# A change to a kernel

A Trainium2 kernel in Tile for eight cores. Each change is traced through the code before it is run; then its result is given, and at the end why.

## The inputs

From the reference program:

~~~python
D_MODEL = 2048
BATCH = 1
SEQ = 256
DEPTH = 1
CHUNK = 64
HEAD_DIM = 64
A_Q_HEADS = D_MODEL // 2 // HEAD_DIM
A_KV_HEADS = A_Q_HEADS // 8
A_GROUP = A_Q_HEADS // A_KV_HEADS
A_WINDOW = 128
A_WINDOW_CHUNKS = A_WINDOW // CHUNK
B_HEADS = D_MODEL // 2 // HEAD_DIM
B_LEFT_CHUNKS = 8
B_REL_CLIP = 256
T5_BUCKETS = 32
T5_MAX_DIST = 128
D_FF = -(-8 * D_MODEL // (3 * 256)) * 256
A_QW = A_Q_HEADS * HEAD_DIM
A_KVW = A_KV_HEADS * HEAD_DIM
B_W = B_HEADS * HEAD_DIM
IN_COLS = A_QW + 2 * A_KVW + 3 * B_W + 2 * D_MODEL
EPS = 1e-6
NEG = -1e30
kernel_name = 'hybrid_swa_sink_chunk_relbias_block'
_drawn_inputs = setup_float32
def setup_float32(seed: int = 0) -> dict:
    key = jax.random.key(0)
    ks = jax.random.split(key, 17)
    def nrm(k, shape, scale):
        return jax.random.normal(k, shape, jnp.float32) * scale
    return {
        'x': nrm(ks[0], (BATCH, SEQ, D_MODEL), 1.0),
        'norm_mix_g': 1.0 + nrm(ks[1], (DEPTH, D_MODEL), 0.02),
        'w_in': nrm(ks[2], (DEPTH, D_MODEL, IN_COLS), D_MODEL ** -0.5),
        'q_norm_a': 1.0 + nrm(ks[3], (DEPTH, HEAD_DIM), 0.02),
        'k_norm_a': 1.0 + nrm(ks[4], (DEPTH, HEAD_DIM), 0.02),
        'sink_a': nrm(ks[5], (DEPTH, A_Q_HEADS), 1.0),
        't5_bias': nrm(ks[6], (T5_BUCKETS, A_Q_HEADS), 0.3),
        'q_norm_b': 1.0 + nrm(ks[7], (DEPTH, HEAD_DIM), 0.02),
        'k_norm_b': 1.0 + nrm(ks[8], (DEPTH, HEAD_DIM), 0.02),
        'rel_bias_b': nrm(ks[9], (DEPTH, B_HEADS, 2 * B_REL_CLIP + 1), 0.3),
        'w_branch_a': nrm(ks[10], (DEPTH, A_QW, D_MODEL), A_QW ** -0.5),
        'w_branch_b': nrm(ks[11], (DEPTH, B_W, D_MODEL), B_W ** -0.5),
        'w_out': nrm(ks[12], (DEPTH, D_MODEL, D_MODEL), D_MODEL ** -0.5),
        'norm_ffn_g': 1.0 + nrm(ks[13], (DEPTH, D_MODEL), 0.02),
        'w_ffn_gate': nrm(ks[14], (DEPTH, D_MODEL, D_FF), D_MODEL ** -0.5),
        'w_ffn_up': nrm(ks[15], (DEPTH, D_MODEL, D_FF), D_MODEL ** -0.5),
        'w_ffn_down': nrm(ks[16], (DEPTH, D_FF, D_MODEL), D_FF ** -0.5),
    }
def setup_float32(seed=0):
    import zlib
    import numpy as np
    out = dict(_drawn_inputs(seed))
    spreads = {}
    factors = {'norm_mix_g': 8.0,
     'q_norm_a': 8.0,
     'k_norm_a': 8.0,
     'sink_a': 8.0,
     'q_norm_b': 8.0,
     'k_norm_b': 8.0,
     'norm_ffn_g': 3.788}
    for name, (base, spread) in spreads.items():
        noise = np.random.default_rng([zlib.crc32(name.encode()), seed]).standard_normal(out[name].shape)
        drawn = base * np.exp(spread * noise) if base else spread * noise
        out[name] = __import__('jax').numpy.asarray(drawn.astype(out[name].dtype))
    for name, factor in factors.items():
        out[name] = (out[name] * factor).astype(out[name].dtype)
    return out
def setup_inputs():
    return {k: jnp.asarray(v).astype(jnp.bfloat16) for k, v in setup_float32(0).items()}
~~~

## The kernel

This version passes the check below.

~~~python
import ml_dtypes
import numpy as np
import concourse.bass as bass
from concourse import mybir
AX = ("core_a", "core_b", "hbm")
BF = mybir.dt.bfloat16
F16 = mybir.dt.float16
F32 = mybir.dt.float32
I32 = mybir.dt.int32
ALU = mybir.AluOpType
ACT = mybir.ActivationFunctionType
XY = mybir.AxisListType
ET = mybir.EngineType
EPS = 1e-6
NEG = -1e30
def input_shard_spec():
    return {
        "w_branch_a": (None, None, AX),
        "w_branch_b": (None, None, AX),
        "w_out": (None, None, AX),
        "w_ffn_gate": (None, None, AX),
        "w_ffn_up": (None, None, AX),
        "w_ffn_down": (None, None, AX),
        "norm_ffn_g": (None, AX),
    }
def _bucket_onehot():
    rel = np.arange(-256, 128)
    nb, max_exact = 16, 8
    ret = (rel > 0).astype(np.int32) * nb
    n = np.abs(rel)
    large = max_exact + (
        np.log(np.maximum(n, 1) / max_exact) / np.log(128 / max_exact) * (nb - max_exact)
    ).astype(np.int32)
    large = np.minimum(large, nb - 1)
    b = ret + np.where(n < max_exact, n, large)
    return (b[None, :] == np.arange(32)[:, None]).astype(ml_dtypes.bfloat16)
def _masks():
    m = np.zeros((2, 128, 256), np.float32)
    m[0, :64, 192:] = NEG
    m[1, :64, 192:] = NEG
    m[1, :64, :64] = NEG
    m[1, 64:, :128] = NEG
    return m[:, ::-1].astype(ml_dtypes.bfloat16)
def kernel(tc, ins, outs):
    nc = tc.nc
    PE, DVE, AC, PL, SP = nc.tensor, nc.vector, nc.scalar, nc.gpsimd, nc.sync
    G = [list(range(8))]
    out = outs[0]
    eye = np.eye(128, dtype=np.float32)
    c_ident = nc.inline_tensor(
        np.concatenate([eye, eye[::-1]], 1).astype(ml_dtypes.bfloat16), name="c_ident"
    )
    c_onehot = nc.inline_tensor(_bucket_onehot(), name="c_onehot")
    c_masks = nc.inline_tensor(_masks(), name="c_masks")
    fl = np.zeros((8, 2), np.float32)
    fl[:4, 0] = 1.0
    fl[4:, 1] = 1.0
    c_flags = nc.inline_tensor(fl, name="c_flags")
    e_dram = nc.dram_tensor("e_dram", [4, 384], BF)
    def ids(e):
        pid = e.partition_id()
        a = pid // 4
        g = pid % 4
        return pid, a, g
    def within(v, lo, hi):
        return nc.s_assert_within(
            v, lo, hi,
            skip_runtime_bounds_check_because="one of the two terms is always zero: pid // 4 is 0 or 1",
        )
    sp_pid, sp_a, sp_g = ids(SP)
    offq = 1280 + sp_g * 256 - sp_a * 1280
    offk = (1 - sp_a) * (1280 + sp_g * 256) + 1024
    offv = (1 - sp_a) * (2304 + sp_g * 256) + 1024
    dv_pid, dv_a, dv_g = ids(DVE)
    pl_pid, pl_a, pl_g = ids(PL)
    win = ins["w_in"][0].rearrange("(k p) n -> p k n", p=128)
    x = ins["x"][0].rearrange("(t p) d -> p t d", p=128)
    sb = tc.sbuf_pool(name="sb", bufs=1)
    tmp = tc.sbuf_pool(name="tmp", bufs=2)
    ps = tc.psum_pool(name="ps", bufs=1)
    with sb as sb, tmp as tmp, ps as ps, tc.manual_schedule(engines={ET.PE, ET.SP, ET.DVE, ET.Activation}):
        def bank(tag="acc", dt=F32, shape=None, bufs=None):
            return ps.tile(
                shape or [128, 512], dt, tag=tag, name=tag,
                bufs=bufs or {"acc": 4, "tp": 2, "pd": 2}[tag],
            )
        oT_all = sb.tile([128, 8, 2, 256], BF, name="oT_all")
        mT_all = sb.tile([128, 2, 8, 2, 128], BF, name="mT_all")
        hT_all = sb.tile([128, 2, 8, 2, 128], BF, name="hT_all")
        ss_all = sb.tile([128, 8, 2], F32, name="ss_all")
        act_all = sb.tile([128, 5, 8, 256], BF, name="act_all")
        acth_all = sb.tile([128, 9, 256], BF, name="acth_all")
        out_all = sb.tile([128, 2, 8, 256], BF, name="out_all")
        shared = [oT_all, mT_all, hT_all, ss_all, act_all, acth_all, out_all]
        zt = sb.tile([128, 256], BF, name="zt")
        DVE.memset(zt[:], 0.0)
        wz = bank()
        for i in range(13):
            PE.matmul(wz[:, 0:256], zt[:, 0:128], zt[:], start=True, stop=True)
        onesb = sb.tile([128, 1], BF, name="onesb")
        DVE.memset(onesb[:], 1.0)
        warm = sb.tile([128, 1], F32, name="warm")
        DVE.memset(warm[:], 0.0)
        ident2 = sb.tile([128, 256], BF, name="ident2")
        xs = sb.tile([128, 2, 2048], BF, name="xs", tag="xs")
        def load_x(j, e=SP):
            e.dma_start(
                out=xs[:, :, j * 512 : (j + 1) * 512], in_=x[:, :, j * 512 : (j + 1) * 512]
            )
        load_x(0, AC)
        AC.dma_start(out=ident2[:], in_=c_ident[:, :])
        ident = ident2[:, 0:128]
        flip = ident2[:, 128:256]
        par = sb.tile([16, 128], BF, name="par")
        AC.dma_start(out=par[:], in_=ins["norm_mix_g"][0].rearrange("(k p) -> k p", p=128))
        load_x(1, AC)
        AC.activation(warm[:], warm[:], ACT.Sqrt)
        wqkv = sb.tile([128, 3, 16, 256], BF, name="wqkv", tag="wqkv")
        def load_sec(s, off, k, n=4):
            return SP.dma_start(
                out=wqkv[:, s, k : k + n, :], in_=win[:, k : k + n, bass.ds(off, 256)]
            )
        load_sec(0, offk, 0)
        load_x(2)
        load_sec(0, offk, 4)
        load_x(3)
        load_sec(0, offk, 8)
        load_sec(0, offk, 12)
        for k in range(0, 16, 4):
            load_sec(1, offq, k)
        load_sec(2, offv, 0)
        load_sec(2, offv, 4)
        flags = sb.tile([128, 2], F32, name="flags")
        PL.dma_start(
            out=flags[:], in_=c_flags[bass.ds(pl_pid, 1), :].partition_broadcast(128)
        )
        t5s = sb.tile([32, 4], BF, name="t5s")
        PL.dma_start(out=t5s[:], in_=ins["t5_bias"][:, bass.ds(pl_g * 4, 4)])
        rbs = sb.tile([4, 384], BF, name="rbs")
        PL.dma_start(out=rbs[:], in_=ins["rel_bias_b"][0, bass.ds(pl_g * 4, 4), 0:384])
        oneh = sb.tile([32, 384], BF, name="oneh")
        PL.dma_start(out=oneh[:], in_=c_onehot[:, :])
        par2 = sb.tile([6, 128], BF, name="par2")
        for i, n in enumerate(("q_norm_a", "k_norm_a", "q_norm_b", "k_norm_b")):
            src = ins[n][0:1, :]
            dup = bass.AP(src.tensor, src.offset, [[64, 1], [0, 2], [1, 64]])
            PL.dma_start(
                out=par2[2 + i : 3 + i, :].rearrange("o (r d) -> o r d", r=2), in_=dup
            )
        PL.dma_start(out=par2[0:2, :], in_=ins["norm_ffn_g"][0].rearrange("(k p) -> k p", p=128))
        hds, kos, vos = [], [], []
        for j in range(4):
            hds.append(DVE.snap(within((1 - dv_a) * j + dv_a * (dv_g // 2), 0, 3)))
            kos.append(DVE.snap(within((1 - dv_a) * (64 * j) + dv_a * (dv_g // 2) * 64, 0, 192)))
            vos.append(
                PL.snap(within((1 - pl_a) * (64 * j) + pl_a * (128 + (pl_g // 2) * 64), 0, 192))
            )
        touch = sb.tile([128, 8], BF, name="touch")
        DVE.tensor_copy(touch[:], zt[:, bass.ds(kos[0], 8)])
        tp = bank("tp", BF, [128, 1024])
        PE.transpose(tp[:, 0:16], par[:, :], ident[0:16, 0:16])
        prm = sb.tile([128, 16], F32, name="prm")
        DVE.tensor_copy(prm[:], tp[:, 0:16])
        xT = sb.tile([128, 16, 256], F16, name="xT", tag="xT")
        ssx = sb.tile([128, 2, 4], F32, name="ssx")
        prmb = prm[:].rearrange("p (k o) -> p k o", o=1)
        def xgroup(q):
            tp = bank(("tp", "pd", "pd", "tp")[q % 4], BF, [128, 1024])
            for i in range(2):
                k = 2 * q + i
                for t in range(2):
                    PE.transpose(
                        tp[:, i * 256 + t * 128 : i * 256 + t * 128 + 128],
                        xs[:, t, k * 128 : (k + 1) * 128], ident,
                    )
            if q % 2 == 0:
                DVE.tensor_tensor(
                    xT[:, 2 * q : 2 * q + 2, :],
                    tp[:, 0:512].rearrange("p (k r) -> p k r", k=2),
                    prmb[:, 2 * q : 2 * q + 2, :].to_broadcast([128, 2, 256]), ALU.mult,
                )
            else:
                for i in range(2):
                    k = 2 * q + i
                    AC.activation(
                        xT[:, k, :], tp[:, i * 256 : (i + 1) * 256], ACT.Copy, scale=prm[:, k : k + 1]
                    )
        def rsqrt(dst, z, n):
            y = dst
            DVE.tensor_scalar(
                y.bitcast(I32), z.bitcast(I32), -0.5, float(0x5F3759DF), ALU.mult, ALU.add
            )
            for _ in range(2):
                a = tmp.tile([128, n], F32, name="nwt", tag="nwt%d" % n)
                DVE.tensor_mul(a[:], y, y)
                DVE.scalar_tensor_tensor(a[:], a[:], -0.5, z, ALU.mult, ALU.mult)
                DVE.scalar_tensor_tensor(y, a[:], 1.5, y, ALU.add, ALU.mult)
        def sect(s):
            p = bank()
            def part(k0, k1):
                for k in range(k0, k1):
                    for t in range(2):
                        PE.matmul(
                            p[:, t * 256 : (t + 1) * 256], xT[:, k, t * 128 : (t + 1) * 128],
                            wqkv[:, s, k, :], start=(k == 0 and t == 0), stop=(k == 15),
                            skip_group_check=True,
                        )
            return p, part
        def rnorm(p, z, r):
            sq = tmp.tile([128, 512], BF, name="sq")
            AC.activation(sq[:], p[:], ACT.Square)
            ssq = tmp.tile([128, 2, 4], F32, name="ssq")
            DVE.reduce_sum(ssq[:], sq[:].rearrange("p (t h d) -> p t h d", t=2, h=4), XY.X)
            DVE.scalar_tensor_tensor(
                z[:, 0:8].rearrange("p (t h) -> p t h", t=2), ssq[:], 1.0 / 64,
                epsx[:].rearrange("p (t o) -> p t o", o=1).to_broadcast([128, 2, 4]),
                ALU.mult, ALU.add,
            )
            AC.activation(r[:], z[:], ACT.Sqrt)
            DVE.reciprocal(r[:], r[:])
            return r[:, 0:8].rearrange("p (t h) -> p t h", t=2)
        onesh = sb.tile([128, 128], BF, name="onesh")
        PL.memset(onesh[:], 1.0)
        def diag2(r, nm):
            hi = sb.tile([128, 2], BF, name="hi" + nm)
            lo = sb.tile([128, 2], F32, name="lo" + nm)
            hf = sb.tile([128, 2], F32, name="hf" + nm)
            DVE.tensor_copy(hi[:], r)
            DVE.tensor_copy(hf[:], hi[:])
            DVE.tensor_sub(lo[:], r, hf[:])
            d = sb.tile([128, 2, 2, 128], BF, name="dg" + nm)
            for t in range(2):
                AC.activation(d[:, t, 0, :], ident, ACT.Copy, scale=hf[:, t : t + 1])
                AC.activation(d[:, t, 1, :], ident, ACT.Copy, scale=lo[:, t : t + 1])
            return d
        def row_bcast(p, d):
            for t in range(2):
                for i in range(2):
                    PE.matmul(
                        p[:, t * 128 : (t + 1) * 128], onesh[:], d[:, t, i, :],
                        start=(i == 0), stop=(i == 1),
                    )
        def transposed(src, nm):
            tp = bank("tp", F16, [128, 1024])
            for c in range(2):
                for t in range(2):
                    PE.transpose(
                        tp[:, c * 256 + t * 128 : c * 256 + (t + 1) * 128],
                        src[:, t, c * 128 : (c + 1) * 128], identh[:],
                    )
            o = sb.tile([128, 2, 256], F16, name=nm)
            v = tp[:, 0:512].rearrange("p (c r) -> p c r", c=2)
            return o, v
        def square(j):
            for t in range(2):
                junk = tmp.tile([128, 512], BF, name="junk", tag="junk%d" % t)
                xj = xs[:, t, j * 512 : (j + 1) * 512]
                if t == 0:
                    AC.activation(junk[:], xj, ACT.Square, accum_out=ssx[:, t, j : j + 1])
                else:
                    DVE.scalar_tensor_tensor(
                        junk[:], xj, 1.0, xj, ALU.mult, ALU.mult, accum_out=ssx[:, t, j : j + 1]
                    )
        pk, kpart = sect(0)
        for q in range(4):
            xgroup(q)
        kpart(0, 4)
        square(0)
        xgroup(4)
        xgroup(5)
        square(1)
        kpart(4, 8)
        xgroup(6)
        xgroup(7)
        kpart(8, 12)
        t5f = sb.tile([32, 4], BF, name="t5f")
        PL.tensor_scalar(t5f[:], t5s[:], flags[0:32, 1:2], None, ALU.mult)
        selb = sb.tile([4, 4], BF, name="selb")
        PL.tensor_scalar(selb[:], ident[0:4, 0:4], flags[0:4, 0:1], None, ALU.mult)
        ep = bank()
        PE.matmul(ep[0:4, 0:384], t5f[:], oneh[:], start=True, stop=False)
        PE.matmul(ep[0:4, 0:384], selb[:], rbs[:], start=False, stop=True)
        es = sb.tile([4, 384], BF, name="es")
        square(2)
        AC.copy(es[:], ep[0:4, 0:384])
        square(3)
        SP.dma_start(out=e_dram[:, :], in_=es[:])
        maskt = sb.tile([128, 256], BF, name="maskt")
        SP.dma_start(
            out=maskt[:],
            in_=c_masks[bass.ds(sp_a, 1), :, :].rearrange("o p c -> (o p) c"),
        )
        sinkb = sb.tile([128, 4], BF, name="sinkb")
        SP.dma_start(
            out=sinkb[:], in_=ins["sink_a"][0:1, bass.ds(sp_g * 4, 4)].partition_broadcast(128)
        )
        load_sec(2, offv, 8)
        load_sec(2, offv, 12)
        ub = sb.tile([128, 4, 257], BF, name="ub")
        SP.dma_start(
            out=ub[:, :, 0:256], in_=bass.AP(e_dram, 1, [[1, 128], [384, 4], [1, 256]])
        )
        wg = sb.tile([128, 2, 16, 256], BF, name="wg", tag="wg")
        for s in range(2):
            off = 4352 + 2048 * s + sp_pid * 256
            for k in range(0, 16, 8):
                SP.dma_start(out=wg[:, s, k : k + 8, :], in_=win[:, k : k + 8, bass.ds(off, 256)])
        xres = sb.tile([128, 2, 256], BF, name="xres")
        PL.tensor_copy(xres[:], xs[:, :, bass.ds(PL.snap(pl_pid * 256), 256)])
        wbr = sb.tile([128, 16, 256], BF, name="wbr")
        for i, n in enumerate(("w_branch_b", "w_branch_a")):
            SP.dma_start(
                out=wbr[:, i * 8 : i * 8 + 8, :],
                in_=ins[n][0].rearrange("(k p) n -> p k n", p=128),
            )
        kpart(12, 16)
        identh = sb.tile([128, 128], F16, name="identh")
        PL.tensor_copy(identh[:], ident)
        msx = sb.tile([128, 2], F32, name="msx")
        DVE.reduce_sum(msx[:], ssx[:], XY.X)
        zk = sb.tile([128, 10], F32, name="zk")
        rk10 = sb.tile([128, 10], F32, name="rk10")
        zx, rx = zk[:, 8:10], rk10[:, 8:10]
        DVE.tensor_scalar(zx, msx[:], 1.0 / 2048, EPS, ALU.mult, ALU.add)
        epsx = sb.tile([128, 2], F32, name="epsx")
        DVE.tensor_scalar(epsx[:], zx, EPS, None, ALU.mult)
        twoI = sb.tile([128, 128], BF, name="twoI")
        PL.tensor_scalar(twoI[:], ident, 2.0, None, ALU.mult)
        negb = sb.tile([128, 1], F32, name="negb")
        PL.tensor_scalar(negb[:], flags[:, 0:1], NEG, None, ALU.mult)
        PL.tensor_scalar(
            ub[:, :, 256:257].rearrange("p j o -> p (j o)"), sinkb[:], flags[:, 1:2], negb[:, 0:1],
            ALU.mult, ALU.add,
        )
        for j in range(4):
            PL.tensor_tensor(ub[:, j, 0:256], ub[:, j, 0:256], maskt[:], ALU.add)
        pq, qpart = sect(1)
        qpart(0, 4)
        qpart(4, 8)
        tp = bank("tp", BF, [128, 1024])
        PE.transpose(tp[:, 0:6], par2[:, :], ident[0:6, 0:6])
        rk = rnorm(pk, zk, rk10)
        prm2 = sb.tile([128, 6], F32, name="prm2")
        prm2_tp = tp
        ksel = sb.tile([128, 2, 4, 64], F16, name="ksel")
        pkv = pk[:].rearrange("p (t n) -> p t n", t=2)
        for j in range(4):
            DVE.tensor_tensor(
                ksel[:, :, j, :], pkv[:, :, bass.ds(kos[j], 64)],
                rk[:, :, bass.ds(hds[j], 1)].to_broadcast([128, 2, 64]), ALU.mult,
            )
        DVE.tensor_copy(prm2[:], prm2_tp[:, 0:6])
        gq = sb.tile([128, 4], F32, name="gq")
        PL.tensor_scalar(gq[:, 0:1], prm2[:, 2:3], 0.125, prm2[:, 3:4], ALU.mult, ALU.mult)
        PL.tensor_scalar(gq[:, 1:2], prm2[:, 4:5], 0.125, prm2[:, 5:6], ALU.mult, ALU.mult)
        PL.tensor_tensor(gq[:, 2:3], gq[:, 0:1], flags[:, 1:2], ALU.mult)
        PL.tensor_scalar(
            gq[:, 3:4], gq[:, 1:2], flags[:, 0:1], gq[:, 2:3], ALU.mult, ALU.add
        )
        gf = sb.tile([128, 2], F32, name="gf")
        PL.tensor_scalar(gf[:], prm2[:, 0:2], 0.5, None, ALU.mult)
        qpart(8, 16)
        pv, vpart = sect(2)
        vpart(0, 2)
        kT, kTp = transposed(ksel[:].rearrange("p t h d -> p t (h d)"), "kT")
        zq = sb.tile([128, 8], F32, name="zq")
        rq8 = sb.tile([128, 8], F32, name="rq8")
        rnorm(pq, zq, rq8)
        AC.copy(kT[:], kTp)
        AC.activation(warm[:], warm[:], ACT.Exp)
        qn = sb.tile([128, 8, 64], F16, name="qn")
        DVE.tensor_tensor(
            qn[:], pq[:].rearrange("p (a d) -> p a d", d=64),
            rq8[:].rearrange("p (h o) -> p h o", o=1).to_broadcast([128, 8, 64]), ALU.mult,
        )
        dgx = diag2(rx, "x")
        vpart(2, 11)
        qT_fin = transposed(qn[:].rearrange("p (t h) d -> p t (h d)", t=2), "qT")
        psS = []
        for j in range(4):
            p = bank("acc" if j < 2 else "pd")
            PE.matmul(p[:, 0:129], flip, ub[:, j, 128:257], start=True, stop=False, skip_group_check=True)
            PE.matmul(p[:, 129:386], flip, ub[:, j, :], start=False, stop=False, skip_group_check=True)
            psS.append(p)
        qT, qTp = qT_fin
        DVE.tensor_scalar(qT[:], qTp, gq[:, 3:4], None, ALU.mult)
        for j in range(4):
            p = psS[j]
            b0, c = (j % 2) * 64, j // 2
            q_, k_ = qT[b0 : b0 + 64, c, :], kT[b0 : b0 + 64, c, :]
            PE.matmul(p[:, 0:128], q_[:, 0:128], k_[:, 0:128], start=False, stop=True, skip_group_check=True)
            PE.matmul(p[:, 129:385], q_[:, 128:256], k_, start=False, stop=True, skip_group_check=True)
        vpart(11, 16)
        P, ls = [], []
        vn = sb.tile([128, 2, 256], BF, name="vn")
        vsel = sb.tile([128, 2, 4, 64], BF, name="vsel")
        def values():
            for t in range(2):
                DVE.tensor_scalar(
                    vn[:, t, :], pv[:, t * 256 : (t + 1) * 256], rx[:, t : t + 1], None, ALU.mult
                )
            for j in range(4):
                PL.tensor_copy(vsel[:, :, j, :], vn[:, :, bass.ds(vos[j], 64)])
        def soft1(j):
            p = psS[j]
            nm = tmp.tile([128, 2], F32, name="nm", bufs=4)
            DVE.reduce_max(nm[:, 1:2], p[:, 129:386], XY.X, negate=True)
            DVE.reduce_max(nm[:, 0:1], p[:, 0:129], XY.X, negate=True)
            pt = sb.tile([128, 386], BF, name="P%d" % j)
            l = tmp.tile([128, 2], F32, name="l", bufs=4)
            AC.activation(pt[:, 0:129], p[:, 0:129], ACT.Exp, bias=nm[:, 0:1], accum_out=l[:, 0:1])
            AC.activation(pt[:, 129:386], p[:, 129:386], ACT.Exp, bias=nm[:, 1:2], accum_out=l[:, 1:2])
            P.append(pt)
            ls.append(l)
        def soft2(j):
            pt, l = P[j], ls[j]
            ri = tmp.tile([128, 2], F32, name="ri", bufs=4)
            DVE.reciprocal(ri[:], l[:])
            DVE.tensor_scalar(pt[:, 0:128], pt[:, 0:128], ri[:, 0:1], None, ALU.mult)
            DVE.tensor_scalar(pt[:, 129:385], pt[:, 129:385], ri[:, 1:2], None, ALU.mult)
        th = sb.tile([128, 2, 2, 2, 128], F32, name="th", tag="th")
        Rx = sb.tile([128, 256], F32, name="Rx")
        def gates(r):
            p = bank()
            def part(n0, n1):
                for n in range(n0, n1):
                    g, k = n // 16, n % 16
                    s_, m = g // 2, g % 2
                    PE.matmul(
                        p[:, g * 128 : (g + 1) * 128], wg[:, s_, k, m * 128 : (m + 1) * 128],
                        xT[:, k, r * 128 : (r + 1) * 128], start=(k == 0), stop=(k == 15),
                    )
            def fin():
                v = th[:, r].rearrange("p s m r -> p (s m) r")
                DVE.tensor_tensor(
                    v, p[:].rearrange("p (g r) -> p g r", g=4),
                    Rx[:, r * 128 : (r + 1) * 128].rearrange("p (o r) -> p o r", o=1).to_broadcast([128, 4, 128]),
                    ALU.mult,
                )
                AC.activation(v, v, ACT.Tanh, scale=0.5)
            return part, fin
        PT = []
        def ptrans(j, on_act=False):
            tp = bank("tp", BF, [128, 1024])
            for i, o in enumerate((0, 129, 257)):
                PE.transpose(tp[:, i * 128 : (i + 1) * 128], P[j][:, o : o + 128], ident)
            o = sb.tile([128, 384], BF, name="PT%d" % j)
            (AC.copy if on_act else DVE.tensor_copy)(o[:], tp[:, 0:384])
            PT.append(o)
        oT = sb.tile([128, 2, 256], BF, name="oT")
        def attnv(c):
            po = bank("pd")
            for jj in range(2):
                j = 2 * c + jj
                o_ = po[jj * 64 : jj * 64 + 64, :]
                PE.matmul(o_[:, 0:128], vsel[:, 0, j, :], PT[j][:, 0:128], start=True, stop=True)
                PE.matmul(o_[:, 128:256], vsel[:, 0, j, :], PT[j][:, 128:256], start=True, stop=False)
                PE.matmul(o_[:, 128:256], vsel[:, 1, j, :], PT[j][:, 256:384], start=False, stop=True)
            return AC.copy(oT[:, c, :], po[:, 0:256])
        cc_cm = tc.collective(
            replica_groups=G, shared_outs=[t[:] for t in shared], sems=24
        )
        with cc_cm as cc:
            nsem = [0]
            def bcast(dst, src, pat):
                s = cc.sems[nsem[0]]
                nsem[0] += 1
                n = cc.remote_dma_broadcast_einops(dst, src, remote_sem=s, repeat=pat)
                cc.wait_inc(s, n, acquire=[dst])
            for j in range(4):
                soft1(j)
            g0, f0 = gates(0)
            g1, f1 = gates(1)
            soft2(0)
            values()
            soft2(1)
            g0(0, 22)
            ptrans(0)
            g0(22, 32)
            pr = bank()
            row_bcast(pr, dgx)
            AC.copy(Rx[:], pr[:, 0:256])
            ptrans(1)
            g0(32, 40)
            soft2(2)
            soft2(3)
            o_done0 = attnv(0)
            bcast(oT_all[:, :, 0, :], oT[:, 0, :], "R p r -> S p R r")
            ptrans(2, True)
            g0(40, 46)
            ptrans(3, True)
            g0(46, 54)
            o_done = attnv(1)
            bcast(oT_all[:, :, 1, :], oT[:, 1, :], "R p r -> S p R r")
            g0(54, 64)
            f0()
            def after(dma, inst):
                tc.add_manual_dep(
                    dma.ins, inst.ins.name,
                    mybir.DependencyInfo(mybir.DependencyClass.Sync, mybir.DependencyReason.DATA),
                    reason="exchange goes into the DMA queues before the later weights",
                )
            wo = sb.tile([128, 16, 256], BF, name="wo", tag="xs")
            wor = ins["w_out"][0].rearrange("(k p) n -> p k n", p=128)
            gr = ins["w_ffn_gate"][0].rearrange("(k p) n -> p k n", p=128)
            ur = ins["w_ffn_up"][0].rearrange("(k p) n -> p k n", p=128)
            wgt0 = sb.tile([128, 16, 256], BF, name="wgt0")
            wmid = sb.tile([128, 16, 768], BF, name="wmid")
            wup1 = sb.tile([128, 16, 384], BF, name="wup1", tag="wg")
            def load_wo(k):
                return SP.dma_start(out=wo[:, k : k + 4, :], in_=wor[:, k : k + 4, :])
            def load_wgt0(k):
                return SP.dma_start(out=wgt0[:, k : k + 4, :], in_=gr[:, k : k + 4, 0:256])
            def load_gb(k, n=2):
                return SP.dma_start(out=wmid[:, k : k + n, 320:768], in_=gr[:, k : k + n, 256:704])
            load_wo(0)
            after(load_wo(4), o_done)
            load_wo(8)
            load_wo(12)
            load_wgt0(0)
            mT = sb.tile([128, 2, 2, 128], BF, name="mT")
            pba = [None, None]
            def br(r, which, lo, c, first, last):
                p = pba[r][which]
                for m in range(2):
                    for i in range(4):
                        PE.matmul(
                            p[:, m * 128 : (m + 1) * 128],
                            wbr[:, (lo + i) * 2 + c, m * 128 : (m + 1) * 128],
                            oT_all[:, lo + i, c, r * 128 : (r + 1) * 128],
                            start=(first and m == 0 and i == 0), stop=(last and i == 3),
                            skip_group_check=True,
                        )
            def br_half(r, m):
                p = bank()
                for w in range(2):
                    for n in range(8):
                        c, i = n // 4, n % 4
                        PE.matmul(
                            p[:, w * 128 : (w + 1) * 128],
                            wbr[:, (4 * w + i) * 2 + c, m * 128 : (m + 1) * 128],
                            oT_all[:, 4 * w + i, c, r * 128 : (r + 1) * 128],
                            start=(w == 0 and n == 0), stop=(n == 7), skip_group_check=True,
                        )
                return p
            def merge_half(r, m, p):
                ta = tmp.tile([128, 128], F32, name="tah")
                tb = tmp.tile([128, 128], F32, name="tbh")
                DVE.scalar_tensor_tensor(tb[:], th[:, r, 1, m], 1.0, p[:, 0:128], ALU.add, ALU.mult)
                DVE.scalar_tensor_tensor(ta[:], th[:, r, 0, m], 1.0, p[:, 128:256], ALU.add, ALU.mult)
                d = DVE.tensor_add(mT[:, r, m], ta[:], tb[:])
                bcast(mT_all[:, r, :, m, :], mT[:, r, m], "R p r -> S p R r")
                return d
            def merge(r):
                pb, pa = pba[r]
                tb = tmp.tile([128, 2, 128], F32, name="tb")
                ta = tmp.tile([128, 2, 128], F32, name="ta")
                va, vb = [q[:, 0:256].rearrange("p (m r) -> p m r", m=2) for q in (pa, pb)]
                DVE.scalar_tensor_tensor(tb[:], th[:, r, 1], 1.0, vb, ALU.add, ALU.mult)
                DVE.scalar_tensor_tensor(ta[:], th[:, r, 0], 1.0, va, ALU.add, ALU.mult)
                d = DVE.tensor_add(mT[:, r], ta[:], tb[:])
                bcast(mT_all[:, r], mT[:, r], "R p m r -> S p R m r")
                return d
            pba[0] = (bank(), bank())
            br(0, 0, 0, 0, True, False)
            br(0, 1, 4, 0, True, False)
            g1(0, 13)
            br(0, 0, 0, 1, False, True)
            br(0, 1, 4, 1, False, True)
            m_done = merge(0)
            after(load_wgt0(4), m_done)
            load_wgt0(8)
            load_wgt0(12)
            load_gb(0)
            g1(13, 64)
            f1()
            for m in range(2):
                m_done = merge_half(1, m, br_half(1, m))
            after(load_gb(2), m_done)
            hg = sb.tile([128, 2, 2, 128], BF, name="hg")
            hhi = sb.tile([128, 2, 2, 128], BF, name="hhi")
            hlo = sb.tile([128, 2, 2, 128], BF, name="hlo")
            sqh = sb.tile([128, 2, 2, 128], BF, name="sqh")
            ph = [[bank("tp", F32, [128, 512]), bank()], [bank("tp", F32, [128, 512]), bank()]]
            pds = [bank("pd"), bank("pd")]
            def resid(r):
                for m in range(2):
                    for i, h_ in enumerate((hhi, hlo)):
                        PE.matmul(
                            pds[r][:, m * 128 : (m + 1) * 128], h_[:, r, m, :], ident,
                            start=(i == 0 and m == 0), stop=False, skip_group_check=True,
                        )
            for r in range(2):
                for m in range(2):
                    PE.matmul(
                        ph[r][m][:, 0:128], xres[:, r, m * 128 : (m + 1) * 128], twoI[:],
                        start=True, stop=False, skip_group_check=True,
                    )
            for r in range(2):
                for m in range(2):
                    p = ph[r][m][:, 0:128]
                    for n in range(16):
                        c, half = n % 8, n // 8
                        PE.matmul(
                            p, wo[:, c * 2 + half, m * 128 : (m + 1) * 128],
                            mT_all[:, r, c, half, :], start=False, stop=(n == 15),
                            skip_group_check=True,
                        )
                    h_done = DVE.tensor_scalar(hg[:, r, m], p, gf[:, m : m + 1], None, ALU.mult)
                    bcast(hT_all[:, r, :, m, :], hg[:, r, m], "R p r -> S p R r")
                    AC.activation(sqh[:, r, m], p, ACT.Square, scale=0.5)
                    AC.copy(hhi[:, r, m], p)
                    DVE.tensor_sub(hlo[:, r, m], p, hhi[:, r, m])
                if r == 0:
                    after(load_gb(4), h_done)
                    load_gb(6)
                else:
                    after(load_gb(8), h_done)
                    load_gb(10)
            resid(0)
            wd = sb.tile([128, 44, 256], BF, name="wd", tag="wqkv")
            wdf = ins["w_ffn_down"][0].rearrange("(c r) n -> c r n", r=704)
            def load_wd(i):
                r0 = i * 128 if i < 2 else i * 128 + 64
                return SP.dma_start(
                    out=wd[:, i * 8 : i * 8 + 8, :],
                    in_=wdf[:, r0 : r0 + 128].rearrange("c p n -> p c n"),
                )
            def load_wdh():
                for par_ in range(2):
                    SP.dma_start(
                        out=wd[par_ * 64 : par_ * 64 + 64, 40:44, :],
                        in_=ins["w_ffn_down"][0].rearrange("(s q r) n -> q r s n", q=2, r=704)[
                            par_, 256:320
                        ],
                    )
            def proj(jobs, order, r=None, between=None):
                for g, grp in enumerate(order):
                    for p, w, c0, lead in jobs:
                        for i, k in enumerate(grp):
                            first = g == 0 and i == 0
                            last = g == len(order) - 1 and i == len(grp) - 1
                            if r is None:
                                o_, h_ = p, hT_all[:, :, k // 2, k % 2, :]
                            else:
                                o_, h_ = p[:, r * 128 : (r + 1) * 128], hT_all[:, r, k // 2, k % 2, :]
                            PE.matmul(
                                o_, w[:, k, c0 : c0 + 128], h_,
                                start=(first and lead and r != 1), stop=last, skip_group_check=True,
                            )
                    if g == 2 and between is not None:
                        between()
            by_half = [list(range(0, 16, 2)), list(range(1, 16, 2))]
            by_chunk = [list(range(q, q + 4)) for q in range(0, 16, 4)]
            whole = [list(range(16))]
            def silu_a(p, nm, lo=0):
                a, t_ = pgs[:, nm, :], tg[:, nm, :]
                DVE.tensor_tensor(a[lo:], p[lo:], Rh[lo:], ALU.mult)
                AC.activation(t_[lo:], a[lo:], ACT.Tanh, scale=0.5)
                PL.tensor_tensor(a[lo:], a[lo:], Rh[lo:], ALU.mult)
            def silu_b(nm, lo=0):
                a, t_ = pgs[:, nm, :], tg[:, nm, :]
                DVE.scalar_tensor_tensor(t_[lo:], t_[lo:], 1.0, a[lo:], ALU.add, ALU.mult)
                return t_
            pgs = sb.tile([128, 6, 256], F32, name="pgs", tag="xT")
            tg = sb.tile([128, 6, 256], F32, name="tg", tag="th")
            def finish_act(m, a, pu_):
                at = sb.tile([128, 256], BF, name="act%d" % m)
                d = DVE.tensor_tensor(at[:], pu_, a, ALU.mult)
                bcast(act_all[:, m, :, :], at[:], "R p r -> S p R r")
                return d
            def pair(tag):
                b_ = bank(tag, F32, [128, 512])
                return b_[:, 0:256], b_[:, 256:512]
            pg0, pg1 = pair("acc")
            first2 = [(pg0, wgt0, 0, True), (pg1, wgt0, 128, False)]
            proj(first2, by_half, 0)
            resid(1)
            pss = bank()
            for t in range(2):
                for m in range(2):
                    PE.matmul(
                        pss[:, t : t + 1], sqh[:, t, m, :], onesb[:, 0:1],
                        start=(m == 0), stop=(m == 1),
                    )
            ssl = sb.tile([128, 2], F32, name="ssl")
            s_done = DVE.tensor_copy(ssl[:], pss[:, 0:2])
            bcast(ss_all[:], ssl[:], "R p t -> S p R t")
            after(load_gb(12, 4), s_done)
            for k in range(0, 16, 4):
                SP.dma_start(out=wmid[:, k : k + 4, 0:320], in_=ur[:, k : k + 4, 0:320])
            for k in range(0, 16, 4):
                SP.dma_start(out=wup1[:, k : k + 4, :], in_=ur[:, k : k + 4, 320:704])
            zh = sb.tile([128, 2], F32, name="zh")
            ssh = sb.tile([128, 2], F32, name="ssh")
            DVE.reduce_sum(ssh[:], ss_all[:].rearrange("p r t -> p t r"), XY.X)
            DVE.tensor_scalar(zh[:], ssh[:], 1.0 / 2048, EPS, ALU.mult, ALU.add)
            rh = sb.tile([128, 2], F32, name="rh")
            rsqrt(rh[:], zh[:], 2)
            Rh = sb.tile([128, 256], F32, name="Rh")
            dgh = diag2(rh[:], "h")
            proj(first2, by_half, 1)
            def row_scale():
                prh = bank()
                row_bcast(prh, dgh)
                DVE.tensor_copy(Rh[:], prh[:, 0:256])
            pg2, pg3 = pair("acc")
            pg4, _ = pair("acc")
            proj(
                [(pg2, wmid, 384, True), (pg3, wmid, 512, False), (pg4, wmid, 640, True)],
                by_chunk,
            )
            row_scale()
            for n, p in enumerate((pg0, pg1, pg2, pg3, pg4)):
                silu_a(p, n)
            a0, a1, a2, a3, a4 = [silu_b(n) for n in range(5)]
            pu0, pu1 = pair("tp")
            px, _ = pair("tp")
            proj([(pu0, wmid, 0, True), (pu1, wmid, 128, False), (px, wmid, 256, True)], by_chunk)
            silu_a(px, 5, 64)
            load_wd(0)
            load_wd(1)
            load_wdh()
            load_wd(2)
            load_wd(3)
            finish_act(0, a0, pu0)
            finish_act(1, a1, pu1)
            ax = silu_b(5, 64)
            ath = sb.tile([64, 256], BF, name="acth")
            DVE.tensor_tensor(ath[:], px[0:64], ax[64:128], ALU.mult)
            bcast(acth_all[0:64, 1:9, :], ath[:], "R p r -> S p R r")
            bcast(acth_all[64:128, 0:8, :], ath[:], "R p r -> S p R r")
            for m, a in ((2, a2), (3, a3), (4, a4)):
                pu_, _ = pair("acc")
                proj([(pu_, wup1, (m - 2) * 128, True)], whole)
                d = finish_act(m, a, pu_)
                if m == 2:
                    after(load_wd(4), d)
            def down(t, parts, last=False):
                ra = slice(t * 128, (t + 1) * 128)
                seq = []
                for i in parts:
                    if i == "h":
                        seq += [(acth_all[:, 1 + 2 * s, ra], 40 + s) for s in range(4)]
                    else:
                        seq += [(act_all[:, i, c, ra], i * 8 + c) for c in range(8)]
                for n, (l_, w_) in enumerate(seq):
                    PE.matmul(
                        pds[t][:, 0:256], l_, wd[:, w_, :], start=False,
                        stop=(last and n == len(seq) - 1), skip_group_check=True,
                    )
            def finish_out(t):
                ot = sb.tile([128, 256], BF, name="ot%d" % t)
                AC.activation(ot[:], pds[t][:, 0:256], ACT.Copy, scale=0.5)
                step = 128 if t == 0 else 32
                for r0 in range(0, 128, step):
                    rr = slice(r0, r0 + step)
                    bcast(out_all[rr, t, :, :], ot[rr, :], "R p n -> S p R n")
                for r0 in range(0, 128, 32):
                    rr = slice(r0, r0 + 32)
                    (AC if t == 1 and (r0 // 32) % 2 else SP).dma_start(
                        out=out[0, t * 128 + r0 : t * 128 + r0 + 32, :],
                        in_=out_all[rr, t, :, :].rearrange("p r n -> p (r n)"),
                    )
            down(0, (0, 1, "h"))
            down(1, (0, 1, "h"))
            down(0, (2,))
            down(1, (2,))
            down(0, (3, 4), True)
            finish_out(0)
            down(1, (3, 4), True)
            finish_out(1)
~~~

## The check

Each version is built for the chip and then run in the instruction-level simulator with its race detector on. The run must end, and the outputs must be finite and agree with the reference within bounds. A version can fail by a data race, a semaphore race, a deadlock, NaN or inf, wrong values, a read of memory that it has not written, or a refusal by the build. The simulator fills memory that was never written with NaN and refuses most reads of bytes that still belong to an earlier tile. Tile gives a tile its slot at its first write; tiles of one tag take their slots in the order in which the code first writes them, while other ready work may be reordered; a deadlock over slots is found when the kernel is built.

## Change 1, to the kernel above

~~~diff
--- before.py
+++ after.py
@@ -2,6 +2,7 @@
 import numpy as np
 import concourse.bass as bass
 from concourse import mybir
+from concourse.libnrt import PhysicalAddress, get_dma_mask_from_physical, logical_to_physical_core_id
 AX = ("core_a", "core_b", "hbm")
 BF = mybir.dt.bfloat16
 F16 = mybir.dt.float16
@@ -749,17 +750,35 @@
                         pds[t][:, 0:256], l_, wd[:, w_, :], start=False,
                         stop=(last and n == len(seq) - 1), skip_group_check=True,
                     )
+            ots = [sb.tile([128, 256], BF, name="ot%d" % t) for t in range(2)]
             def finish_out(t):
-                ot = sb.tile([128, 256], BF, name="ot%d" % t)
-                AC.activation(ot[:], pds[t][:, 0:256], ACT.Copy, scale=0.5)
-                step = 128 if t == 0 else 32
-                for r0 in range(0, 128, step):
-                    rr = slice(r0, r0 + step)
-                    bcast(out_all[rr, t, :, :], ot[rr, :], "R p n -> S p R n")
-                for r0 in range(0, 128, 32):
-                    rr = slice(r0, r0 + 32)
-                    (AC if t == 1 and (r0 // 32) % 2 else SP).dma_start(
-                        out=out[0, t * 128 + r0 : t * 128 + r0 + 32, :],
+                AC.activation(ots[t][:], pds[t][:, 0:256], ACT.Copy, scale=0.5)
+            def gather_out():
+                sems = cc.sems[nsem[0] : nsem[0] + 2]
+                nsem[0] += 2
+                for arm in tc.SwitchCoreId([ET.Pool], n=128):
+                    rank = arm.logical % 8
+                    phys = [
+                        logical_to_physical_core_id(arm.logical - rank + q, arm.node_id_4)
+                        for q in range(8)
+                    ]
+                    masks = [get_dma_mask_from_physical(q, phys[0]) for q in phys]
+                    root = PhysicalAddress.from_phys(phys[0])
+                    for t in range(2):
+                        cc.remote_dma(
+                            out_all[:, t, rank, :], ots[t][:], remote_sem=sems[t], pid=root.pnc,
+                            routing_id=root.rid, dma_engine_mask=masks[rank],
+                        )
+                    if rank == 0:
+                        for t in range(2):
+                            cc.wait_inc(
+                                sems[t], sum(q.bit_count() for q in masks), acquire=[out_all[:, t]]
+                            )
+            def store_out(t):
+                for q in range(4):
+                    rr = slice(q * 32, q * 32 + 32)
+                    (AC if q % 2 else SP).dma_start(
+                        out=out[0, t * 128 + q * 32 : t * 128 + q * 32 + 32, :],
                         in_=out_all[rr, t, :, :].rearrange("p r n -> p (r n)"),
                     )
             down(0, (0, 1, "h"))
@@ -770,3 +789,6 @@
             finish_out(0)
             down(1, (3, 4), True)
             finish_out(1)
+            gather_out()
+            store_out(0)
+            store_out(1)
~~~

### Trace

1. The diff, hunk by hunk.
   - Imports: adds `PhysicalAddress`, `get_dma_mask_from_physical` and `logical_to_physical_core_id`.
   - `ots`: two tiles `ot0` and `ot1`, [128, 256] BF, made before `finish_out`. Names and size are as before.
   - `finish_out(t)`: keeps only the ScalarE copy from `pds[t]` to `ots[t]`. The broadcasts into `out_all` and the stores are gone.
   - `gather_out`: takes two semaphores. In a Pool switch over 128 core ids, each arm sends `ots[t]` to `out_all[:, t, rank, :]` on `phys[0]`. A `wait_inc` is traced only under `if rank == 0`.
   - `store_out(t)`: four DMAs of 32 partitions, alternating SP and AC, from `out_all[rr, t]` to `out`.
   - Tail: `gather_out()`, `store_out(0)`, `store_out(1)` after the second `finish_out`.

2. Semaphores: do two more fit in `sems=24`? The earlier calls to `bcast` number 2 for `oT`, 1 for `merge(0)`, 2 for `merge_half`, 4 for `hT`, 1 for `ss`, 5 for `act` and 2 for `acth`, which is 17. The removed output calls were 1 for t=0 and 4 for t=1, giving 22. The new total is 19, with indices 17 and 18 used by the gather. The slice is taken once, outside the arm loop, so all arms name the same pair.

3. Increment against wait at the root. Sender q uses `masks[rank]`, the mask from its own physical id to `phys[0]`. In the arm of rank 0 the list `masks` covers all eight senders, so the wait is for `sum(q.bit_count() for q in masks)`. Each sender issues one DMA per t with its mask. If each engine in the mask posts one increment, as the Trainium skill on DMA describes for a semaphore counting engines, the sum is exactly the eight contributions. Each t has its own semaphore, so t=1 arrivals cannot meet the t=0 wait. Whether `remote_dma` increments by mask bits lies in code that is not printed.

4. Shapes and slots at the root. The destination `out_all[:, t, rank, :]` is [128, 256] and the source is [128, 256]. For rank 0 the columns are 0 to 255 of the flattened 2048, for rank 3 they are 768 to 1023, and for rank 7 they are 1792 to 2047. The store flattens `p r n` in that order, so the root's output columns match the `w_out` and `w_ffn_down` shards by rank. Partition is dim 0 throughout, so no later dim steps partitions.

5. Producer of the sent data. `ots[0]` is written by `AC.activation(ots[t][:], pds[t][:, 0:256], ...)` after the stop matmul of `down(0, (3, 4), True)`, and `ots[1]` likewise. Both are local tiles read by the Pool arm, so the tracked read-after-write orders the send behind the copy. Nothing rewrites `ots` later, so no overwrite threatens a transfer in flight. PSUM use is unchanged: `pds[0]` and `pds[1]` are the same two `pd` banks and each has the same single ScalarE reader.

6. Can the root's stores run ahead of the gather? `acquire=[out_all[:, t]]` marks both halves at the root's wait on Pool, and `store_out` on SP and AC reads those halves afterwards. The dependency is through the tile, and the switch is traced before the stores. At rank 0 the two halves are complete before they are read.

7. What does a core with rank 1 do? Its arm runs the two sends, both aimed at `root.pnc` and `root.rid`, which come from `phys[0]`. The test `if rank == 0` is false, so no wait is emitted. Rank 4 and rank 7 follow the same path. No deadlock arises from this: the non-root cores wait for no gather increment, and the root's expected eight senders all send.

8. Who writes `out_all` on ranks 1 to 7? The removed line was `bcast(out_all[rr, t, :, :], ot[rr, :], "R p n -> S p R n")`, which filled this buffer on every core and carried a wait on every core. A search of the remaining kernel finds `out_all` in its allocation, in the `shared` list, in the remote destination and the acquire of `gather_out`, and in `store_out`. Listing it in `shared_outs` does not fill it; no printed line fills it on those ranks. All eight remote writes land on the root. So on the other seven cores none of the 128 × 2 × 8 × 256 elements has a writer.

9. Are the stores skipped there? `store_out(0)` and `store_out(1)` stand outside the switch, and their SP and AC instructions carry no rank test. On rank 1 the first is `out[0, 0:32, :]` from `out_all[0:32, 0]`, the last is `out[0, 224:256, :]` from `out_all[96:128, 1]`. All eight DMAs read bytes that no one wrote on that core. The tile has its own name and tag in `sb`, so no earlier tile is shown to have filled those bytes; in the simulator they hold NaN. The suspicion does not close: the read of unwritten memory is followed, if it is let through, by NaN in those cores' `out`.

10. Could the result still be accepted? That would need the check to look only at the root's output and to tolerate unwritten reads elsewhere. The printed rules list a read of memory that was not written as a failure, and no printed line limits the check to rank 0. The before version also filled `out` on all cores. A harness that takes only core 0 remains possible, since the root's data are sound by steps 3 to 6.

11. Weighing. The semaphore count, root shapes, ordering and slots show no fault. The unwritten `out_all` on seven cores is certain on every schedule, and its first event is the store's read, ahead of any NaN comparison in the output. The forecast is therefore a failure by a read of memory never written, with NaN outputs as the neighbouring form and a pass only if the non-root cores are ignored.

Verdict before the run: it reads memory that it has not written, or goes out of bounds (chance of passing: 36 in 100).

### Result

The version read memory that it had not written, or went out of bounds.

~~~text
concourse.bass_interp.WorkerFailure: Worker process crashed during simulation: 3 (exit code 1), 4 (exit code 1), 5 (exit code 1), 6 (exit code 1), 7 (exit code 1), 8 (exit code 1)
Worker 3 raised RuntimeError: Attempt to read data for sbuf tensor out_all_117 (id: 12) accessed memory that's uninitialized
(The other workers' errors are in this exception's `raised`, and on stderr.)
~~~

## Why change 1 failed

Another version passed the same check. Against the failing version:

~~~diff
--- before.py
+++ after.py
@@ -98,6 +98,7 @@
         wz = bank()
         for i in range(13):
             PE.matmul(wz[:, 0:256], zt[:, 0:128], zt[:], start=True, stop=True)
+        DVE.memset(out_all[:], 0.0)
         onesb = sb.tile([128, 1], BF, name="onesb")
         DVE.memset(onesb[:], 1.0)
         warm = sb.tile([128, 1], F32, name="warm")
~~~

`gather_out` sends every core's `ots[t]` only to `phys[0]`: `out_all[:, t, rank, :]` with `pid=root.pnc`. The removed `bcast(out_all[rr, t, :, :], ot[rr, :], "R p n -> S p R n")` had filled `out_all` on all eight cores, which protected the same stores in the passing kernel. Now seven cores have no writer for it, yet `store_out(0)` and `store_out(1)` stand outside the `rank` test, so their eight DMAs run everywhere.

Outside the root the stores are not held for data: `wait_inc` is announced only in the arm of rank 0, and the join pads the other arms to that total. The first read of `out_all` there meets unwritten bytes, which the message names: "accessed memory that's uninitialized". The message and the stated check decide the case.

Hunk 1, `DVE.memset(out_all[:], 0.0)`, gives every core a writer. It silences the check rather than delivering results: the other seven cores store zeros. That this passes shows that their `out` is not compared, likely only the root's is. On a chip (not run), without the memset, those cores would store whatever their SBUF held into outputs that this check, it appears, does not compare.

The trace in hindsight. The forecast was right, and by the real cause: steps 8 and 9 decided it.

Step 6, "the root's wait on Pool": `wait_inc` by default executes nothing on Pool; the stores carry the wait through `acquire`.

Step 7, "the non-root cores wait for no gather increment": loosely put, since the stores there, after the join, do wait for the root's total; the join pads the semaphore up to it on those cores, so the step's conclusion of no deadlock stands.

Step 8, "All eight remote writes land on the root": two per core make sixteen, eight per half.

Step 3 rested on unprinted `remote_dma` code, as it said; the passing version supports the total in simulation. Step 10's doubt is settled: unwritten reads on other cores fail, while zeros there pass. Step 2's 17, 22 and 19 recount correctly.

To carry over. When an all-core broadcast becomes a gather to one core, check on every other core whether a later read of the destination, here stores outside the `rank` test, still has a writer.
